# A hybrid transformer block with convolution, self-attention, cross-attention and feed-forward

A Trainium2 kernel in Tile, and a series of changes to it. Each change is traced through the code, then its result is given.

The kernel keeps activations with features on the 128 partitions and streams weights from DRAM in halves of 256-column chunks. `split` turns a half into a rounded leading part, copied by ScalarE, and a residual, subtracted on VectorE or GpSimd; `rows` then adds three partial products into one PSUM bank, clearing its status bits only at the first matmul. The depthwise convolution is cut into steps held by the generators `on_v` and `on_g`, and `convolve` draws them between the projections at a priority value raised by 1500. The printed PSUM tags are `mm`, `s` and `pt` with two banks each and `o` and `s0` with one. Semaphores follow from tracked reads and writes of tiles, while `behind` and `in_line` add ordering edges inside one engine's queue.

## The kernel

This version passes the check below. Parts that the changes do not touch are left out, as marked.

~~~python
import math
from contextlib import ExitStack
from itertools import chain, islice
import concourse.bass as bass
import concourse.tile as tile
from concourse import mybir
from concourse._compat import with_exitstack
F32 = mybir.dt.float32
F32R = mybir.dt.float32r
AF = mybir.ActivationFunctionType
ALU = mybir.AluOpType
AX = mybir.AxisListType
P = 128
D = 1024
S = 256
NB = D // P
HEADS = 16
GROUPS = 4
HD = 64
TAPS = 31
PAD = TAPS - 1
D_FF = 2816
NF = D_FF // P
BUCKETS = 32
MAX_DIST = 128
EPS = 1e-6
BIG = 1e30
NCMP = 15
MIX = 6
ON_G = 16
FIRST, PERIODS, AFTER, LEFT = 6, (6, 7, 5, 5, 6, 5, 4, 2), 2, 2
WARM = 10
FAST, STEPS = 7, (7, 0, 1, 2, 8, 3, 4, 5, 6)
CHUNKS = (
# ... lines 35 to 41 left out
CHUNK_AT = {n: i for i, n in enumerate(CHUNKS)}
POOLED = CHUNKS[CHUNK_AT["u3"]:CHUNK_AT["gc0"]]
PP_GMIX, PP_GX, PP_GF, PP_GO, PP_LG, PP_LB, PP_DB = (NB * i for i in range(7))
PP_DW = 7 * NB
PP_POS = PP_DW + NB * TAPS
PP_SOP = PP_POS + 32
PP_W2K = PP_SOP + 32
PP_W2V = PP_W2K + P
PP_END = PP_W2V + HD
CP_ID, CP_CM, CP_HM = 0, P, P + 2
CP_GS = CP_HM + 8
CP_END = CP_GS + 3 * HEADS
# ... lines 54 to 66 left out
def _groups():
    far = [S - 1 - (16 * n + 31) for n in range(16)]
    rows = [(_buckets()[d] + 1 if d >= 0 else 0) + 1 for d in far]
    groups, n = [], 0
    while n < 16:
        m = n
        while m < 16 and sum(rows[n:m + 1]) <= P:
            m += 1
        groups.append(list(range(n, m)))
        n = m
    return rows, groups
CROWS, CGROUPS = _groups()
RT_CB = 512
RT_END = RT_CB + 16 * HEADS
@with_exitstack
def tile_hybrid_block(
    ctx: ExitStack,
    tc: tile.TileContext,
    xt: bass.AP,
    memt: bass.AP,
    wst: bass.AP,
    wgn: bass.AP,
    wfo: bass.AP,
    gfo: bass.AP,
    w1: bass.AP,
    pp: bass.AP,
    cp: bass.AP,
    rel: bass.AP,
    cb: bass.AP,
    out: bass.AP,
):
    nc = tc.nc
    PSUM = bass.MemoryType.PSUM
    sb = ctx.enter_context(tc.tile_pool(name="sb", bufs=1))
    mmp = ctx.enter_context(tc.tile_pool(name="mmp", bufs=2, space=PSUM))
    axp = ctx.enter_context(tc.tile_pool(name="axp", bufs=1, space=PSUM))
    drp = ctx.enter_context(tc.tile_pool(name="drp", bufs=1, space=bass.MemoryType.DRAM))
    def long(name, slot, shape=(P, NB, S), dt=F32):
        return sb.tile(list(shape), dt, tag=f"L{slot}", name=name)
    def longs(names, slots, dt=F32R):
        return [long(n, i, dt=dt) for n, i in zip(names, slots)]
    def twin(name, dt=F32R, at=0):
        t = sb.tile([P, 2 * NB * S + 128], dt, tag="LL", name=name)[:, at:at + 2 * NB * S].rearrange("p (c k s) -> p c k s", c=2, k=NB)
        return t, t[:, 0], t[:, 1]
    def small(name, shape, dt=F32, tag=None, bufs=1):
        return sb.tile(shape, dt, tag=tag or name, name=name, bufs=bufs)
    def bank(name):
        four.append(0)
        if "s" in four[0] and len(four) % 2:
            return axp.tile([P, 2, S], F32, tag="s", name=name, bufs=2)
        return mmp.tile([P, 2, S], F32, tag="mm", name=name)
    four = ["s"]
    def aux(name, shape, tag, bufs):
        return axp.tile(shape, F32, tag=tag, name=name, bufs=bufs)
    def f(ap):
        return ap.bitcast(F32)
# ... lines 123 to 129 left out
    nc.vector.memset(eps_t[:, 1:2], 256.0 * EPS)
    def roots(at):
        return nc.scalar.activation(table[:, at:at + 1], eps_t[:, 0:1], AF.Sqrt)
    ident = cpt[:, CP_ID:CP_ID + P]
    eps1, eps256 = eps_t[:, 0:1], eps_t[:, 1:2]
    def col(base, j):
        return ppt[:, base + j:base + j + 1]
    def split(w, shape, name):
        if name in apart:
            hi = apart[name]()[:, 64:].rearrange("p (k c) -> p k c", k=shape[1])
        else:
            hi = small(f"{name}h", shape, F32R, tag="whi", bufs=5)
        if name in apart:
            lo = aparts[name]().rearrange("p (k c) -> p k c", k=shape[1])
        else:
            lo = small(f"{name}l", shape, F32R, tag="wlo", bufs=5)
        n = 2 if name == "k1_0" else shape[1]
        with behind(*first.get(name, ())):
            copies = [nc.scalar.activation(hi[:, at:at + n], w[:, at:at + n], AF.Copy) for at in range(0, shape[1], n)]
            eng = nc.gpsimd if name[:-2] in POOLED else nc.vector
            for at in range(0, shape[1], n):
                low = eng.tensor_tensor(out=lo[:, at:at + n], in0=w[:, at:at + n], in1=f(hi[:, at:at + n]), op=ALU.subtract)
        splits[name] = copies[-1], low
        return hi, lo
    first, splits, apart = {}, {}, {}
    aparts = {}
    def set_apart(name, tag, low=None):
        pair = []
        def hi():
            pair.append(sb.tile([P, 1024 + 64 if low else 2 * 1024 + 112], F32R, tag=tag, name=f"{name}h"))
            return pair[0][:, 0:1024 + 64]
        def lo():
            if low:
                return sb.tile([P, 1024 + 112], F32R, tag=low, name=f"{name}l")[:, 112:]
            return pair[0][:, 1024 + 112:]
        apart[name], aparts[name] = hi, lo
    set_apart("k3_0", "L14", "L10")
    set_apart("xq1_0", "LL")
# ... lines 168 to 171 left out
    def behind(*marks):
        stack = ExitStack()
        for m in marks:
            stack.enter_context(tc.issue_after(m.ins))
        return stack
    loads, held = {}, {}
    def ahead(name, slot, pieces=(4, 4)):
        w = held[name] = long(f"{name}w", slot, (P, NB, 256))
        at = 0
        for n in pieces:
            nc.sync.dma_start(w[:, at:at + n], wst[CHUNK_AT[name]][:, at:at + n])
            at += n
    def raw(name, i):
        if name in held:
            return held[name][:, 4 * i:4 * i + 4]
        w = small(f"{name}_{i}", [P, 4, 256], tag="w", bufs=4)
        loads[f"{name}_{i}"] = nc.sync.dma_start(w, wst[CHUNK_AT[name]][:, 4 * i:4 * i + 4])
        return w
    def halved(name, i):
        return split(raw(name, i), [P, 4, 256], f"{name}_{i}")
    def half(src, name):
        if name in held:
            w = held[name]
        else:
            w = small(name, list(src.shape), tag="w", bufs=4)
        nc.sync.dma_start(w, src)
        return split(w, list(src.shape), name)
    def product(o, wh, wl, xh, xl, start, stop):
        nc.tensor.matmul(o, lhsT=wh, rhs=xh, start=start, stop=False)
        nc.tensor.matmul(o, lhsT=wh, rhs=xl, start=False, stop=False)
        nc.tensor.matmul(o, lhsT=wl, rhs=xh, start=False, stop=stop)
    last = []
    def in_line():
        return behind(*last)
    def rows(ps, w, x, i, nat=False, line=True):
        for row, (wi, xi) in enumerate(((0, 0), (0, 1), (1, 0))):
            for b in range(2):
                cs = slice(b * P, b * P + P)
                for k in range(4):
                    kb = 4 * i + k
                    lhsT, rhs = (x[xi][:, kb, cs], w[wi][:, k]) if nat else (w[wi][:, k, cs], x[xi][:, kb])
                    with in_line() if line else ExitStack():
                        mm = nc.tensor.matmul(ps[:, b], lhsT=lhsT, rhs=rhs, start=row + b + kb == 0, stop=kb == NB - 1 and row == 2 and b == 1)
            if line:
                last[:] = [mm]
            yield
    def sweep(*args, **kw):
        for _ in rows(*args, **kw):
            pass
    in_order = CHUNKS[CHUNK_AT["kc"]:CHUNK_AT["pw0"]]
    def gemm(name, x, nat=False):
        ps = bank(f"ps_{name}")
        for i in range(2):
            sweep(ps, halved(name, i), x, i, nat, name in in_order)
        return ps
    def gemm_nat(name, x):
        return gemm(name, x, True)
    def whole(name, x):
        ps = bank(f"ps_{name}")
        for i in range(2):
            w = raw(name, i)
            for k in range(4):
                kb = 4 * i + k
                for b in range(2):
                    cs = slice(b * P, b * P + P)
                    mm = nc.tensor.matmul(ps[:, b], lhsT=w[:, k, cs], rhs=x[:, kb], start=kb + b == 0, stop=kb == NB - 1 and b == 1)
        last[:] = [mm]
        return ps
    def by_halves(names, x):
        pss = [mmp.tile([P, 2, S], F32, tag="mm", name=f"ps_{n}") if j < 2 else aux(f"ps_{n}", [P, 2, S], "s", 2)
               for j, n in enumerate(names)]
        for i in range(2):
            for n, ps in zip(names, pss):
                sweep(ps, halved(n, i), x, i, line=False)
                if i:
                    yield n, ps
    def part(hi, lo, src):
        copy = nc.scalar.activation(hi, src, AF.Copy)
        low = nc.vector.tensor_tensor(out=lo, in0=src, in1=f(hi), op=ALU.subtract)
        return copy, low
    def folded(a, eng):
        n = a.shape[1]
        while n > 1:
            n //= 2
            eng.tensor_tensor(out=a[:, 0:n], in0=a[:, 0:n], in1=a[:, n:2 * n], op=ALU.add)
        return a[:, 0]
    def newton(v, name):
# ... lines 259 to 268 left out
        return g
    def rnorm(sq, name, scale=1.0, tag="o"):
        ps = aux(f"rn_{name}", [P, 2, 2], tag, 1)
        sqs = sq if isinstance(sq, list) else [sq]
# ... lines 273 to 283 left out
    def spread(r, name, tag="o"):
        ps = aux(f"sp_{name}", [P, S], tag, 1)
        for tb in range(2):
            nc.tensor.matmul(ps[:, tb * P:tb * P + P], lhsT=r[:, tb:tb + 1].to_broadcast([P, P]), rhs=ident,
                             start=True, stop=True)
        return ps
    warm = aux("warm", [P, P], "o", 1)
    for _ in range(WARM):
        nc.tensor.matmul(warm, lhsT=ones, rhs=ones, start=True, stop=True)
    memh, meml, hh, hl, kxh, kxl = longs(("memh", "meml", "hh", "hl", "kxh", "kxl"), range(6))
    mem, h = (memh, meml), (hh, hl)
    mem_t, hf = longs(("mem_t", "hf"), (6, 9), F32)
    _, xt_t, sq = twin("xtsq", F32)
    w = held["k0"] = long("k0w", 10, (P, NB, 256))
    for at in range(0, NB, 2):
        eng = nc.sync if at == 4 else nc.scalar
        eng.dma_start(mem_t[:, at:at + 2], memt[:, at:at + 2])
        nc.sync.dma_start(w[:, at:at + 2], wst[CHUNK_AT["k0"]][:, at:at + 2])
    ahead("k1", 14, (2, 2, 4))
    for i in range(2):
        nc.sync.dma_start(xt_t[:, 4 * i:4 * i + 4], xt[:, 4 * i:4 * i + 4])
    nc.sync.dma_start(cpt, cp)
    nc.sync.dma_start(ppt, pp)
    for name, slot in (("k2", 12), ("k3", 11), ("u0", 13)):
        ahead(name, slot)
    roots(0)
    small("gap", [P, 16])
    def kx(j):
        ps = gemm(f"k{j}", mem) if j else whole("k0", mem_t)
        with behind(*first["x3"] if j > 1 else ()):
            part(kxh[:, 2 * j:2 * j + 2], kxl[:, 2 * j:2 * j + 2], ps[:])
    kx(0)
    for i in range(2):
        hs = slice(4 * i, 4 * i + 4)
        part(memh[:, hs], meml[:, hs], mem_t[:, hs])
    kx(1)
    for i in range(2):
# ... lines 321 to 326 left out
    for i in range(4):
        hs = slice(2 * i, 2 * i + 2)
        for kb in (2 * i, 2 * i + 1):
            vec = nc.vector.scalar_tensor_tensor(out=hf[:, kb], in0=xt_t[:, kb], scalar=col(PP_GMIX, kb),
                                                 in1=r1, op0=ALU.mult, op1=ALU.mult)
        first[f"x{i}"] = part(hh[:, hs], hl[:, hs], hf[:, hs])
        if i == 2:
            first["k3_1"] = first["x0"][0], vec
    for name, i in (("u0_0", 2), ("u0_1", 3), ("u1_0", 3), ("u1_1", 3)):
        first[name] = first[f"x{i}"]
    for j in range(2, 4):
        kx(j)
    vp = [small(f"vt{j}", [P, 2, PAD + S], tag="vt", bufs=4) for j in range(NB // 2)]
    vt = [vp[j // 2][:, j % 2] for j in range(NB)]
    for j in range(NB // 2):
        nc.vector.memset(vp[j][:, :, :PAD], 0.0)
    yt = long("yt", 6)
    def product_of(j, t, to):
        for i in range(2):
            nc.scalar.activation(to[:, i], vt[j + i][:, t:t + S], AF.Identity, scale=col(PP_DW + TAPS * (j + i), t),
                                 bias=col(PP_DB, j + i) if t == 0 else 0.0)
    def taps_v(j, ts, out):
        acc = aux(f"yp{j}", [P, 2, S], "pt", 2)
        product_of(j, ts[0], acc)
        for n, t in enumerate(ts[1:]):
            to = out if t == ts[-1] else acc
            if n % 3 == 2:
                pr = small(f"vw{j}_{t}", [P, 2, S], tag="vw", bufs=4)
                product_of(j, t, pr)
                nc.vector.tensor_tensor(out=to, in0=acc, in1=pr, op=ALU.add)
                yield
                continue
            for i in range(2):
                nc.vector.scalar_tensor_tensor(out=to[:, i], in0=vt[j + i][:, t:t + S], scalar=col(PP_DW + TAPS * (j + i), t),
                                               in1=acc[:, i], op0=ALU.mult, op1=ALU.add)
                yield
    def taps_g(j, ts):
        y = yt[:, j:j + 2]
        for t in ts:
            pr = y if t == 0 else small(f"vw{j}_{t}", [P, 2, S], tag="vw", bufs=4)
            for i in range(2):
                v, w = vt[j + i][:, t:t + S], col(PP_DW + TAPS * (j + i), t)
                if t % MIX == MIX - 1:
                    nc.gpsimd.tensor_scalar(out=pr[:, i], in0=v, scalar1=w, scalar2=0.0, op0=ALU.mult, op1=ALU.add)
                else:
                    nc.scalar.activation(pr[:, i], v, AF.Identity, scale=w, bias=col(PP_DB, j + i) if t == 0 else 0.0)
            if t > 0:
                nc.gpsimd.tensor_tensor(out=y, in0=y, in1=pr, op=ALU.add)
            yield
    def joined(j, other):
        nc.gpsimd.tensor_tensor(out=yt[:, j:j + 2], in0=yt[:, j:j + 2], in1=other, op=ALU.add)
        yield
    part67 = small("part67", [P, 2, S], tag="pr", bufs=4)
    taps = range(TAPS)
    def by_turns(a, b, alone):
        yield from islice(a, alone)
        for _ in a:
            yield
            yield next(b, None)
        yield from b
    on_v = chain(by_turns(taps_v(0, taps, yt[:, 0:2]), taps_v(2, taps, yt[:, 2:4]), 18),
                 by_turns(taps_v(4, taps, yt[:, 4:6]), taps_v(6, taps[ON_G:], part67), 0))
    on_g = chain(taps_g(6, taps[:ON_G]), joined(6, part67))
    def convolve(n_v, n_g, *marks):
        here = tc.cur_priority
        tc.cur_priority = here + 1500
        with behind(*marks):
            for _ in range(n_v):
                next(on_v, None)
            for _ in range(n_g):
                next(on_g, None)
        tc.cur_priority = here
# ... lines 399 to 423 left out
    line = drp.tile([HEADS, 8, 384], F32, name="line")
    nc.sync.dma_start(line, rel_sb.unsqueeze(1).to_broadcast([HEADS, 8, 384]))
    row = line[:]
    def bias_of(hp):
        t = small(f"nb{hp}", [P, 2, S], tag="nb", bufs=2)
        for k in range(2):
            nc.sync.dma_start(t[:, k], bass.AP(tensor=row.tensor, offset=row.offset + 8 * 384 * (2 * hp + k) + P - 1,
                                               ap=[[384 - 16, 8], [-1, 16], [1, S]]))
        return t
    w1t = long("w1t", 14, (P, 2, 16, HD))
    with behind(loads["u7_1"]):
        nc.sync.dma_start(w1t, w1)
    zz = small("zz", [P, 2, 4 * 64], tag="pr", bufs=4)
    nc.vector.memset(zz, 0.0)
    zins = long("zins", 13, (P, 2, 16, GROUPS, 16))
    for kv, name in enumerate(("kc", "vc")):
        ps = gemm(name, h)
        zin = zins[:, kv]
        nc.vector.memset(zin[:, :, :, NCMP:], 0.0)
        for odd in range(2):
            for lo, g in ((0, 0), (64, 1)):
                at = (PP_POS if lo == 64 * odd else PP_SOP) + 16 * kv
                view = ps[lo:lo + 64, :, odd:S]
                vec = nc.vector.tensor_tensor(
                    out=zin[64 * odd:64 * odd + 64, :, g::2, 0:NCMP],
                    in0=bass.AP(tensor=view.tensor, offset=view.offset, ap=[list(view.ap[0]), [2, 16], [S, 2], [16, NCMP]]),
                    in1=ppt[lo:lo + 64, at:at + 16].unsqueeze(2).unsqueeze(3).to_broadcast([64, 16, 2, NCMP]), op=ALU.add)
        convolve(8, 1, vec)
    kcp = small("kcp", [P, GROUPS, 2, 16], F32R)
    vcs = small("vcs", [P, 2, HD], tag="sg", bufs=3)
    vals = long("vals", 12, (P, 2, HEADS * HD))
    vcm = vals[:, 0].rearrange("p (h d) -> p h d", h=HEADS)
    vst = vals[:, 1].rearrange("p (t b c) -> p t b c", t=2, b=2)
    def hidden():
        z_ps = aux("z_ps", [P, 64], "o", 1)
        for l in range(16):
            for kv in range(2):
                nc.tensor.matmul(z_ps[HD * kv:HD * kv + HD], lhsT=w1t[:, kv, l], rhs=zins[:, kv, l].rearrange("p g n -> p (g n)"),
                                 start=l == 0, stop=l == 15)
        zs = small("zs", [P, 64], tag="zs", bufs=2)
        nc.scalar.activation(zs, z_ps, AF.Sigmoid)
        nc.vector.tensor_tensor(out=zz[:HD, 0, :64], in0=z_ps[:HD], in1=zs[:HD], op=ALU.mult)
        nc.vector.tensor_tensor(
            out=zz[HD:, 1].rearrange("p (g r n) -> p g r n", g=GROUPS, r=4),
            in0=z_ps[HD:].rearrange("p (g n) -> p g n", g=GROUPS).unsqueeze(2).to_broadcast([HD, GROUPS, 4, 16]),
            in1=zs[HD:].rearrange("p (g n) -> p g n", g=GROUPS).unsqueeze(2).to_broadcast([HD, GROUPS, 4, 16]), op=ALU.mult)
    def compressed():
        kc_ps = aux("kc_ps", [P, GROUPS, 16], "s0", 1)
        nc.tensor.matmul(kc_ps, lhsT=ppt[:, PP_W2K:PP_W2K + P], rhs=zz[:, 0, :64].rearrange("p (g n) -> p g n", g=GROUPS),
                         start=True, stop=True)
        part(kcp[:, :, 0], kcp[:, :, 1], kc_ps[:])
        vc_ps = aux("vc_ps", [P, 2, HD], "o", 1)
        for i in range(2):
            nc.tensor.matmul(vc_ps[:, i], lhsT=zz[:, 1, i * P:i * P + P], rhs=ppt[:, PP_W2V:PP_W2V + HD],
                             start=True, stop=True)
        nc.scalar.activation(vcs, vc_ps, AF.Copy)
    qt = twin("qt")[1:]
    for j in range(4):
        ps = gemm(f"q{j}", h)
        q0, q1 = ([qt[j // 2][:, 4 * (j % 2) + 2 * b + k] for b in range(2)] for k in range(2))
        for b in range(2):
            nc.scalar.activation(q0[b][0:64], ps[0:64, b], AF.Copy, scale=-0.125)
            act = nc.scalar.activation(q1[b][64:128], ps[64:128, b], AF.Copy, scale=-0.125)
        for b in range(2):
            nc.vector.scalar_tensor_tensor(out=q0[b][64:128], in0=ps[0:64, b], scalar=-0.125, in1=f(q0[b][0:64]),
                                           op0=ALU.mult, op1=ALU.subtract)
            vec = nc.vector.scalar_tensor_tensor(out=q1[b][0:64], in0=ps[64:128, b], scalar=-0.125, in1=f(q1[b][64:128]),
                                                 op0=ALU.mult, op1=ALU.subtract)
        convolve(8, 2, act, vec)
        with behind(*last):
            if j == 0:
                hidden()
            elif j == 2:
                compressed()
    kdh, kdl = (long(n, i, (P, GROUPS, 2, S), F32R) for n, i in (("kdh", 10), ("kdl", 14)))
    for br, name in enumerate(("ks", "kw")):
        ps = gemm(name, h)
        for lo, g in ((0, 0), (64, 1)):
            for to in (lo, 64 - lo):
                act = nc.scalar.activation(kdh[to:to + 64, g::2, br], ps[lo:lo + 64], AF.Copy)
        for lo, g in ((0, 0), (64, 1)):
            for to in (lo, 64 - lo):
                vec = nc.vector.tensor_tensor(out=kdl[to:to + 64, g::2, br], in0=ps[lo:lo + 64],
                                              in1=f(kdh[lo:lo + 64, g::2, br]), op=ALU.subtract)
        convolve(6, 1, act, vec)
    for br, name in enumerate(("vs", "vw")):
        ps = gemm_nat(name, h)
        act = nc.scalar.activation(vst[:, :, br], ps, AF.Copy)
        convolve(10, 1, act, splits[name + "_1"][1])
    ng = 3 * HEADS
    wg = small("wg", [P, NB, 64])
    nc.sync.dma_start(wg, wgn)
    g_ps = aux("g_ps", [P, S], "s0", 1)
    for kb in range(NB):
        nc.tensor.matmul(g_ps[64 * (kb % 2):64 * (kb % 2) + 64], lhsT=wg[:, kb], rhs=hf[:, kb], start=kb < 2, stop=kb >= NB - 2)
    sgn = small("sgn", [P, S], tag="sg", bufs=3)
    igd = small("igd", [P, HEADS, 2, 2])
    igc = small("igc", [P, 2, HEADS])
    convolve(8 * TAPS, TAPS, nc.scalar.activation(sgn, g_ps, AF.Copy))
    sga, sgc = longs(("sga", "sgc"), (11, 13), F32)
    ysum = small("ysum", [P, 2, S], tag="vw", bufs=4)
    def layer_norm_sum():
        nc.gpsimd.tensor_tensor(out=ysum, in0=yt[:, 0:2], in1=yt[:, 2:4], op=ALU.add)
        for j in (6, 4):
            nc.gpsimd.tensor_tensor(out=ysum, in0=ysum, in1=yt[:, j:j + 2], op=ALU.add)
        return folded(ysum, nc.gpsimd)
    def layer_norm_squares(total):
        mu = aux("mu", [P, S], "o", 1)
        nc.tensor.matmul(mu, lhsT=ones, rhs=total, start=True, stop=True)
        ssum = small("ssum", [P, 2, S], tag="vw", bufs=4)
        for j in range(0, NB, 2):
            js = slice(j, j + 2)
            nc.vector.tensor_tensor(out=yt[:, js], in0=yt[:, js], in1=mu.unsqueeze(1).to_broadcast([P, 2, S]),
                                    op=ALU.subtract)
            if j == 0:
                nc.scalar.activation(ssum, yt[:, js], AF.Square)
            else:
                sq2 = small(f"sq2_{j}", [P, 2, S], tag="vt", bufs=4)
                nc.scalar.activation(sq2, yt[:, js], AF.Square)
                nc.vector.tensor_tensor(out=ssum, in0=ssum, in1=sq2, op=ALU.add)
        return folded(ssum, nc.vector)
    def layer_norm_scale(r):
        rl = small("rl", [P, S], tag="sg", bufs=3)
        nc.scalar.activation(rl, spread(r, "l"), AF.Copy)
        for j in range(0, NB, 2):
            js = slice(j, j + 2)
            nc.vector.tensor_tensor(out=yt[:, js], in0=yt[:, js], in1=rl.unsqueeze(1).to_broadcast([P, 2, S]), op=ALU.mult)
    def gate(j, few=iter(())):
        ps = bank(f"ps_ga{j}")
        for i in range(2):
            for _ in rows(ps, halved(f"ga{j}", i), h, i):
                for _ in range(3):
                    next(few, None)
        return nc.scalar.activation(sga[:, 2 * j:2 * j + 2], ps, AF.Copy if j == 3 else AF.Sigmoid)
    sums = small("sums", [P, HEADS, 2, 2])
    sumc = small("sumc", [P, 2, HEADS])
    mins = small("mins", [P, HEADS, 2, 2])
    def qh(hd, qb):
        return qt[hd // 8][:, hd % 8, qb * P:qb * P + P]
    def compressed_scores():
        for qb in range(2):
            cs_ps = aux(f"cs_ps{qb}", [P, HEADS, 2, 16], "s", 2)
            for hd in range(HEADS):
                with in_line():
                    last[:] = [nc.tensor.matmul(cs_ps[:, hd], lhsT=qh(hd, qb), rhs=kcp[:, hd // 4], start=True, stop=True)]
                yield
            for i in range(2):
                nc.vector.tensor_tensor(out=nsc[:, qb], in0=cs_ps[:, :, i], in1=nsc[:, qb], op=ALU.add)
    few = compressed_scores()
    four[0] = ""
    gate(0, few)
    gate(1, few)
    for _ in few:
        pass
    gt_ps = aux("gt_ps", [P, 2, ng], "o", 1)
    for tb in range(2):
        nc.tensor.matmul(gt_ps[:, tb], lhsT=sgn[:, tb * P:tb * P + P], rhs=cpt[:, CP_GS:CP_GS + ng], start=tb == 0, stop=tb == 1)
    sgt = small("sgt", [P, 2, ng], tag="sg", bufs=3)
    nc.scalar.activation(sgt, gt_ps, AF.Sigmoid)
    nc.vector.reciprocal(igc, sgt[:, :, 0:HEADS])
    vec = nc.vector.reciprocal(igd.rearrange("p h t b -> p t b h"),
                               sgt[:, :, HEADS:3 * HEADS].rearrange("p t (b h) -> p t b h", b=2))
    hm = cpt[:, CP_HM:CP_HM + 8].unsqueeze(2).to_broadcast([P, 8, HD])
    with behind(vec):
        for i in range(2):
            nc.vector.tensor_tensor(out=vcm[:, 8 * i:8 * i + 8], in0=vcs[:, i].unsqueeze(1).to_broadcast([P, 8, HD]), in1=hm,
                                    op=ALU.mult)
    mark = gate(2)
    def compressed_weights(*marks):
        mc = small("mc", [P, 2, HEADS])
        with behind(*marks, mins_of[1]):
            nc.vector.tensor_reduce(out=mc, in_=nsc, axis=AX.X, op=ALU.min)
            nc.vector.tensor_tensor(out=nsc, in0=nsc, in1=mc.unsqueeze(3).to_broadcast([P, 2, HEADS, 16]), op=ALU.subtract)
            with behind(copies[0]):
                nc.scalar.activation(nsc, nsc, AF.Exp, scale=-1.0)
            nc.vector.tensor_reduce(out=sumc, in_=nsc, axis=AX.X, op=ALU.add)
            nc.vector.scalar_tensor_tensor(out=sumc, in0=sumc, scalar=1e-30, in1=igc, op0=ALU.max, op1=ALU.mult)
            nc.vector.reciprocal(sumc, sumc)
            nc.vector.tensor_tensor(out=sumc, in0=sumc, in1=cpt[:, CP_CM:CP_CM + 2].unsqueeze(2).to_broadcast([P, 2, HEADS]), op=ALU.mult)
            nc.vector.tensor_tensor(out=nsc, in0=nsc, in1=sumc.unsqueeze(3).to_broadcast([P, 2, HEADS, 16]), op=ALU.mult)
    def heads_of(hp):
        return 2 * hp, 2 * hp + 1
    def scores(hp):
        g = hp // 2
        nbp = bias_of(hp)
        s0 = aux(f"s0_{hp}", [P, 2, 2, P], "s0", 1)
        p0 = small(f"p0_{hp}", [P, 2, 2, P], tag="p0", bufs=2)
        s1s, p1 = [], []
        def later_half(hd):
            s1 = aux(f"s1_{hd}", [P, 2, S], "s", 2)
            with in_line():
                for i, t in enumerate((kdh, kdl)):
                    mm = nc.tensor.matmul(s1, lhsT=qh(hd, 1), rhs=t[:, g].rearrange("p b t -> p (b t)"), start=i == 0, stop=i == 1)
            last[:] = [mm]
            s1s.append(s1)
        later_half(2 * hp)
        for k, hd in enumerate(heads_of(hp)):
            with in_line():
                for i, t in enumerate((kdh, kdl)):
                    mm = nc.tensor.matmul(s0[:, k], lhsT=qh(hd, 0), rhs=t[:, g, :, 0:P], start=i == 0, stop=i == 1)
        last[:] = [mm]
        later_half(2 * hp + 1)
        for k, hd in enumerate(heads_of(hp)):
            for br in range(2):
                red = nc.vector.tensor_tensor_reduce(out=p0[:, k, br], in0=s0[:, k, br], in1=nbp[:, k, P:S], scale=1.0, scalar=3e38,
                                                     op0=ALU.add, op1=ALU.min, accum_out=mins[:, hd, 0, br:br + 1])
        for k, hd in enumerate(heads_of(hp)):
            p1.append(small(f"p1_{hd}", [P, 2, S], tag="pr", bufs=4))
            for br in range(2):
                with behind(red):
                    low = nc.vector.tensor_tensor_reduce(out=p1[k][:, br], in0=s1s[k][:, br], in1=nbp[:, k], scale=1.0, scalar=3e38,
                                                   op0=ALU.add, op1=ALU.min, accum_out=mins[:, hd, 1, br:br + 1])
        mins_of.append(low)
        if hp == 1:
            first["gc2_1"] = red,
        return p0, p1
    def weights(hp, p0, p1, *late):
        exp = []
        for qb in range(2):
# ... lines 643 to 660 left out
    def turned(name, srcs):
        ps = aux(f"pt_{name}", [P, 4, P], *(("pt", 2) if name[0] == "a" else ("s0", 1)))
        with in_line():
            for i, src in enumerate(srcs):
                mm = nc.tensor.transpose(ps[:, i], src, ident)
        last[:] = [mm]
        t = small(f"ptt_{name}", [P, 4, P], tag="vt" if name[0] == "a" else "vw", bufs=4)
        copies.append(nc.scalar.activation(t, ps, AF.Copy))
        return t
# ... lines 670 to 694 left out
    def gated(g, o_ps):
        gs = slice(2 * g, 2 * g + 2)
        nc.vector.tensor_tensor(out=sga[:, gs], in0=o_ps, in1=sga[:, gs], op=ALU.mult)
# ... lines 698 to 716 left out
    def rest(n):
        for _ in range(n):
            next(work)
# ... lines 720 to 761 left out
    def pw(j):
        js = slice(2 * j, 2 * j + 2)
        nc.vector.tensor_tensor(out=sgc[:, js], in0=gemm(f"pw{j}", (zh, zl)), in1=sgc[:, js], op=ALU.mult)
# ... lines 765 to 822 left out
    def first_queries():
        pss = [bank(f"ps_xq{j}") for j in range(2)]
        for i in range(2):
            for j, ps in enumerate(pss):
                sweep(ps, halved(f"xq{j}", i), xg, i)
        return pss
    def cross_queries(j):
        ps = pss[j] if j < 2 else gemm(f"xq{j}", xg)
        queries[j] = [small(f"xq{c}{j}", [P, 2 * S + 48], F32R, tag="vt", bufs=4)[:, 48:].rearrange("p (d s) -> p d s", d=2) for c in "hl"]
        marks = part(queries[j][0][:], queries[j][1][:], ps[:])
        if j == 1:
            first["xo0_0"] = first["xo0_1"] = marks
        if j == 0:
            first["xq3_1"] = marks
# ... lines 837 to 862 left out
    def cross_output(j):
        o_ps = aux(f"xo_ps{j}", [P, 2, S], ("o", "s0")[j % 2], 1)
        for xi, yi in ((0, 0), (1, 0), (0, 1)):
            for db in range(2):
                cs = slice(256 * j + db * P, 256 * j + db * P + P)
                for mb in range(2):
                    mm = nc.tensor.matmul(o_ps[:, db], lhsT=(vxh, vxl)[xi][:, mb, cs], rhs=(pxh, pxl)[yi][:, 2 * j + mb],
                                          start=xi + yi + db + mb == 0, stop=yi + db + mb == 3)
        last[:] = [mm]
        js = slice(2 * j, 2 * j + 2)
        part(oxh[:, js], oxl[:, js], o_ps[:])
# ... lines 874 to 887 left out
    cross_output(3)
    def later_half(names, x):
        pss = [bank(f"ps_{n}") if j < 2 else aux(f"ps_{n}", [P, 2, S], "s", 2) for j, n in enumerate(names)]
        parts = {}
        for n, ps in zip(names, pss):
            for i in range(2):
                parts[n, i] = halved(n, i)
                if i == 0 or n == names[-1]:
                    with behind(*tail_mark) if n == names[0] else ExitStack():
                        sweep(ps, parts[n, i], x, i, line=False)
            if n == names[2]:
                for ks in ((0, 1), (2, 3)):
                    for m, qs in zip(names[:3], pss):
                        for row, (wi, xi) in enumerate(((0, 0), (0, 1), (1, 0))):
                            for b in range(2):
                                cs = slice(b * P, b * P + P)
                                for k in ks:
                                    nc.tensor.matmul(qs[:, b], lhsT=parts[m, 1][wi][:, k, cs], rhs=x[xi][:, 4 + k], start=False,
                                                     stop=k == 3 and row == 2 and b == 1)
                        if ks[1] == 3:
                            yield m, qs
        yield names[-1], pss[-1]
# ... lines 910 to 920 left out
    def left_sums(i, a, b):
        sd = small(f"sd{i}", [P, 4, P], tag="pr", bufs=4)
        lo, hi = slice(0, P), slice(P, S)
        for n, x, y, op in ((0, a[:, hi], b[:, hi], ALU.add), (1, a[:, lo], a[:, hi], ALU.subtract),
                            (2, sd[:, 0], a[:, lo], ALU.subtract), (3, b[:, lo], sd[:, 2], ALU.subtract)):
            nc.vector.tensor_tensor(out=sd[:, n], in0=x, in1=y, op=op)
        k = 2 * i
        part(uh[k // 6][:, k % 6, hi], ul[k // 6][:, k % 6, hi], sd[:, 0])
        part(sums_of[0][i], sums_of[1][i], sd[:, 1:4])
    def residual_first():
        banks = [[aux(f"fo{c}_{tb}", [P, 512], t, n) for tb, (t, n) in enumerate(ts)]
                 for c, ts in enumerate(((("pt", 2), ("pt", 2)), (("o", 1), ("s0", 1))))]
        for c in range(2):
            for tb in range(2):
                for k in range(4):
                    nc.tensor.matmul(banks[c][tb][:, k * P:k * P + P], lhsT=x2[:, 4 * c + k, tb * P:tb * P + P], rhs=ident,
                                     is_transpose=True, start=k == 0, stop=False)
        return banks
    raw_of, dif_of = {}, {}
    def pair_raw(i):
        r = raw_of[i] = long(f"for{i}", (14, 9)[i % 2], (P, 4, 512))
        for c in range(2):
            nc.sync.dma_start(r[:, 2 * c:2 * c + 2], wfo[c, :, 2 * i:2 * i + 2])
    early = []
    def early_blocks():
        r = raw_of[0]
        for n, tags in ((0, ("nb", "nb")), (1, ("nsc", "wg")), (3, ("vw", "vw"))):
            hi, lo = (small(f"foe{c}{n}", [P, 512], F32R, tag=t, bufs={"nb": 2, "vw": 4}.get(t, 1)) for c, t in zip("hl", tags))
            part(hi[:], lo[:], r[:, n])
            early.append((hi, lo))
    def pair_sums(i):
        r = raw_of[i]
        t = dif_of[i] = long(f"fot{i}", (10, 0)[i % 2], (P, 4, 512))
        for n, x, y in ((slice(0, 2), r[:, 2:4], r[:, 0:4:2]), (2, r[:, 3], t[:, 0]), (3, r[:, 1], t[:, 2])):
            nc.vector.tensor_tensor(out=t[:, n], in0=x, in1=y, op=ALU.subtract)
# ... lines 956 to 987 left out
    def plain_raw(i, c):
        w = small(f"fo{c}_{i}", [P, 2, 512], tag="w", bufs=4)
        nc.sync.dma_start(w, wfo[c, :, 2 * i:2 * i + 2])
        return split(w, [P, 2, 512], f"fo{c}_{i}")
    def u_of(kb, tb):
        return [u[kb // 6][:, kb % 6, tb * P:tb * P + P] for u in (uh, ul)]
    def three(o, t, w, start=False, stop=False, cs=wide):
        for n, (x, y) in enumerate(((0, 0), (1, 0), (0, 1))):
            mm = nc.tensor.matmul(o[:, cs], lhsT=t[x], rhs=w[y][:, cs], start=start and n == 0, stop=stop and n == 2)
        return mm
    def of(pair, k):
        return [w[:, k] for w in pair]
    def plain(c, tb, ws, i, stop=False, cs=wide, to=None):
        for k in range(2):
            mm = three(accs[c][tb] if to is None else to, u_of(2 * i + k, tb), of(ws[c], k),
                       to is not None and i == ends[0] and k == 0, stop and k == 1, cs)
        return mm
    def fast_step(i):
# ... lines 1006 to 1020 left out
        if not shared:
            shared[:] = ([mmp.tile([P, 512], F32, tag="mm", name=f"fos{n}") for n in range(2)]
# ... lines 1023 to 1050 left out
    def total(tb, c, ps, cs=wide):
        nc.vector.tensor_tensor(out=xs[:, tb, c, cs], in0=ps[:, cs], in1=xs[:, tb, c, cs], op=ALU.add)
    def square(tb, c, cs, at):
        nc.scalar.activation(p1[:, cs], xs[:, tb, c, cs], AF.Square, accum_out=ss[:, tb, at:at + 1])
    def gained(tb, c, cs):
        return (nc.vector if c else nc.gpsimd).tensor_tensor(out=x3[:, tb, c, cs], in0=xs[:, tb, c, cs], in1=gf[:, c, cs], op=ALU.mult)
    def root(tb, at):
        nc.scalar.activation(rr[:, tb:tb + 1], ss[:, tb, at:at + 1], AF.Sqrt, scale=1.0 / D, bias=ss[:, tb, 0:1])
        r = rr[:, tb:tb + 1]
        nc.vector.reciprocal(r, r)
        return r
    def to_dram(eng, tb, c):
        eng.dma_start(out[tb * P:tb * P + P, 512 * c:512 * c + 512], x3[:, tb, c])
    def mean(tb, *more):
        nc.vector.tensor_scalar(out=ss[:, tb, 0:1], in0=ss[:, tb, 0:1], scalar1=1.0 / D, scalar2=EPS, op0=ALU.mult, op1=ALU.add)
# ... lines 1066 to 1099 left out
    nc.vector.tensor_scalar(out=both[:, 384:1024], in0=both[:, 384:1024], scalar1=r, scalar2=None, op0=ALU.mult)
    nc.scalar.activation(both[:, 0:384], both[:, 0:384], AF.Copy, scale=r)
    to_dram(nc.scalar, 1, 0)
    to_dram(nc.sync, 1, 1)
_OUTS = [((S, D), "float32")]
def kernel(**inputs):
    import numpy as _np
    import concourse.bacc as _bacc
    import concourse.tile as _tile
    from concourse import mybir as _mybir
    from concourse.bass_utils import run_bass_kernel_spmd as _run
    x = {n: _np.asarray(v) for n, v in inputs.items()}
    def rows(w):
        return w.reshape(-1, P, w.shape[-1]).transpose(1, 0, 2)
    def feat(v):
        return v.reshape(NB, P).T
    win, xkv, fin = rows(x["w_in"][0]), rows(x["xkv_w"][0]), rows(x["ffn_in_w"][0])
    pw, wo, xq, xo = (rows(x[n][0]) for n in ("conv_pw_w", "w_out", "xq_w", "xo_w"))
    def two(w, a, b):
        return _np.concatenate([w[:, :, a:a + P], w[:, :, b:b + P]], axis=2)
    src = {}
    for j in range(4):
        c = slice(256 * j, 256 * j + 256)
        src[f"k{j}"], src[f"v{j}"] = xkv[:, :, :D][:, :, c], xkv[:, :, D:][:, :, c]
        src[f"q{j}"] = win[:, :, 2048:3072][:, :, c]
        src[f"gc{j}"], src[f"ga{j}"] = win[:, :, 4656:5680][:, :, c], win[:, :, 5680:6704][:, :, c]
        src[f"pw{j}"], src[f"wo{j}"], src[f"xq{j}"], src[f"xo{j}"] = pw[:, :, c], wo[:, :, c], xq[:, :, c], xo[:, :, c]
    for j in range(8):
        src[f"u{j}"] = two(win, P * j, D + P * j)
    for i, n in enumerate(("kc", "vc", "ks", "vs", "kw", "vw")):
        src[n] = win[:, :, 3072 + 256 * i:3328 + 256 * i]
    for j in range(NF):
        src[f"f{j}"] = two(fin, P * j, D_FF + P * j)
# ... lines 1133 to 1159 left out
    for i in range(383):
# ... lines 1161 to 1163 left out
        else:
            rel[BUCKETS, P + i] = BIG
    cb = _np.zeros((P, len(CGROUPS), S), x["x"].dtype)
    for i, ns in enumerate(CGROUPS):
        at = 0
        for n in ns:
            mask = at + CROWS[n] - 1
            rel[at:mask, RT_CB + HEADS * n:RT_CB + HEADS * n + HEADS] = x["rel_bias"][:CROWS[n] - 1]
            rel[mask, RT_CB + HEADS * n:RT_CB + HEADS * n + HEADS] = 1.0
            for q in range(S):
                d = q - (16 * n + 31)
                if n < NCMP and d >= 0:
                    cb[at + bucket[d], i, q] = -1.0
                else:
                    cb[mask, i, q] = BIG
            at = mask + 1
    ins = {
        "xt": rows(x["x"][0].T), "memt": rows(x["mem"][0].T), "wst": wst, "wgn": _np.pad(win[:, :, 4608:4656], ((0, 0), (0, 0), (0, 16))),
        "wfo": wfo, "gfo": gfo, "w1": w1, "pp": pp, "cp": cp, "rel": rel, "cb": cb,
    }
    nc = _bacc.Bacc("TRN2", target_bir_lowering=False, num_devices=1, dynamic_dma_scratch_size=1024)
    arrays, args = {}, []
    for name, a in ins.items():
        a = _np.ascontiguousarray(a)
        arrays[f"in_{name}_dram"] = a
        args.append(nc.dram_tensor(f"in_{name}_dram", a.shape, _mybir.dt.from_np(a.dtype), kind="ExternalInput").ap())
    for i, (shape, dtype) in enumerate(_OUTS):
        dt = _mybir.dt.from_np(_np.dtype(dtype))
        args.append(nc.dram_tensor(f"out_{i}_dram", shape, dt, kind="ExternalOutput").ap())
    with _tile.TileContext(nc, schedule_with_timeline_sim=True) as tc:
        tile_hybrid_block(tc, *args)
    r = _run(nc, [arrays], core_ids=[0])
    got = r.results[0]["out_0_dram"]
    return _np.ascontiguousarray(got.reshape(1, S, D))
~~~

## The check

Each version is built for the chip and then run in the instruction-level simulator with its race detector on. The run must end, and the outputs must be finite and agree with the reference within bounds. A version can fail by a data race (a PSUM bank conflict among them), a semaphore race, a deadlock, NaN or inf, wrong values, a read of memory that it has not written, or a refusal by the build. The simulator fills memory that was never written with NaN and refuses most reads of bytes that still belong to an earlier tile. Tile gives a tile its slot at its first write; tiles of one tag take their slots in the order in which the code first writes them, while other ready work may be reordered; a deadlock over slots is found when the kernel is built.

## Change 1, to the kernel above

This one passes the check and is taken as given; a later change starts from it.

~~~diff
--- before.py
+++ after.py
@@ -84,6 +84,7 @@
     tc: tile.TileContext,
     xt: bass.AP,
     memt: bass.AP,
+    wk: bass.AP,
     wst: bass.AP,
     wgn: bass.AP,
     wfo: bass.AP,
@@ -297,9 +298,11 @@
     w = held["k0"] = long("k0w", 10, (P, NB, 256))
     for at in range(0, NB, 2):
         eng = nc.sync if at == 4 else nc.scalar
-        eng.dma_start(mem_t[:, at:at + 2], memt[:, at:at + 2])
-        nc.sync.dma_start(w[:, at:at + 2], wst[CHUNK_AT["k0"]][:, at:at + 2])
-    ahead("k1", 14, (2, 2, 4))
+        eng.dma_start(mem_t[:, at:at + 2], memt[at // 2])
+        nc.sync.dma_start(w[:, at:at + 2], wk[at // 2])
+    w = held["k1"] = long("k1w", 14, (P, NB, 256))
+    for at in range(0, NB, 2):
+        nc.sync.dma_start(w[:, at:at + 2], wk[(NB + at) // 2])
     for i in range(2):
         nc.sync.dma_start(xt_t[:, 4 * i:4 * i + 4], xt[:, 4 * i:4 * i + 4])
     nc.sync.dma_start(cpt, cp)
@@ -448,7 +451,7 @@
                     out=zin[64 * odd:64 * odd + 64, :, g::2, 0:NCMP],
                     in0=bass.AP(tensor=view.tensor, offset=view.offset, ap=[list(view.ap[0]), [2, 16], [S, 2], [16, NCMP]]),
                     in1=ppt[lo:lo + 64, at:at + 16].unsqueeze(2).unsqueeze(3).to_broadcast([64, 16, 2, NCMP]), op=ALU.add)
-        convolve(8, 1, vec)
+        convolve(10, 1, vec)
     kcp = small("kcp", [P, GROUPS, 2, 16], F32R)
     vcs = small("vcs", [P, 2, HD], tag="sg", bufs=3)
     vals = long("vals", 12, (P, 2, HEADS * HD))
@@ -489,7 +492,7 @@
                                            op0=ALU.mult, op1=ALU.subtract)
             vec = nc.vector.scalar_tensor_tensor(out=q1[b][0:64], in0=ps[64:128, b], scalar=-0.125, in1=f(q1[b][64:128]),
                                                  op0=ALU.mult, op1=ALU.subtract)
-        convolve(8, 2, act, vec)
+        convolve(10, 2, act, vec)
         with behind(*last):
             if j == 0:
                 hidden()
@@ -505,11 +508,11 @@
             for to in (lo, 64 - lo):
                 vec = nc.vector.tensor_tensor(out=kdl[to:to + 64, g::2, br], in0=ps[lo:lo + 64],
                                               in1=f(kdh[lo:lo + 64, g::2, br]), op=ALU.subtract)
-        convolve(6, 1, act, vec)
+        convolve(7, 1, act, vec)
     for br, name in enumerate(("vs", "vw")):
         ps = gemm_nat(name, h)
         act = nc.scalar.activation(vst[:, :, br], ps, AF.Copy)
-        convolve(10, 1, act, splits[name + "_1"][1])
+        convolve(2 * TAPS * br, 3 - 3 * br, act, splits[name + "_1"][1])
     ng = 3 * HEADS
     wg = small("wg", [P, NB, 64])
     nc.sync.dma_start(wg, wgn)
@@ -519,7 +522,7 @@
     sgn = small("sgn", [P, S], tag="sg", bufs=3)
     igd = small("igd", [P, HEADS, 2, 2])
     igc = small("igc", [P, 2, HEADS])
-    convolve(8 * TAPS, TAPS, nc.scalar.activation(sgn, g_ps, AF.Copy))
+    convolve(0, 2, nc.scalar.activation(sgn, g_ps, AF.Copy))
     sga, sgc = longs(("sga", "sgc"), (11, 13), F32)
     ysum = small("ysum", [P, 2, S], tag="vw", bufs=4)
     def layer_norm_sum():
@@ -555,6 +558,7 @@
                 for _ in range(3):
                     next(few, None)
         return nc.scalar.activation(sga[:, 2 * j:2 * j + 2], ps, AF.Copy if j == 3 else AF.Sigmoid)
+    gate(0)
     sums = small("sums", [P, HEADS, 2, 2])
     sumc = small("sumc", [P, 2, HEADS])
     mins = small("mins", [P, HEADS, 2, 2])
@@ -1111,6 +1115,8 @@
     x = {n: _np.asarray(v) for n, v in inputs.items()}
     def rows(w):
         return w.reshape(-1, P, w.shape[-1]).transpose(1, 0, 2)
+    def by_twos(w):
+        return w.reshape(P, NB // 2, 2, w.shape[-1]).transpose(1, 0, 2, 3)
     def feat(v):
         return v.reshape(NB, P).T
     win, xkv, fin = rows(x["w_in"][0]), rows(x["xkv_w"][0]), rows(x["ffn_in_w"][0])
@@ -1178,7 +1184,8 @@
                     cb[mask, i, q] = BIG
             at = mask + 1
     ins = {
-        "xt": rows(x["x"][0].T), "memt": rows(x["mem"][0].T), "wst": wst, "wgn": _np.pad(win[:, :, 4608:4656], ((0, 0), (0, 0), (0, 16))),
+        "xt": rows(x["x"][0].T), "memt": by_twos(rows(x["mem"][0].T)),
+        "wk": _np.concatenate([by_twos(src["k0"]), by_twos(src["k1"])]), "wst": wst, "wgn": _np.pad(win[:, :, 4608:4656], ((0, 0), (0, 0), (0, 16))),
         "wfo": wfo, "gfo": gfo, "w1": w1, "pp": pp, "cp": cp, "rel": rel, "cb": cb,
     }
     nc = _bacc.Bacc("TRN2", target_bir_lowering=False, num_devices=1, dynamic_dma_scratch_size=1024)
~~~

## Change 2, to the kernel above

~~~diff
--- before.py
+++ after.py
@@ -146,9 +146,8 @@
         n = 2 if name == "k1_0" else shape[1]
         with behind(*first.get(name, ())):
             copies = [nc.scalar.activation(hi[:, at:at + n], w[:, at:at + n], AF.Copy) for at in range(0, shape[1], n)]
-            eng = nc.gpsimd if name[:-2] in POOLED else nc.vector
             for at in range(0, shape[1], n):
-                low = eng.tensor_tensor(out=lo[:, at:at + n], in0=w[:, at:at + n], in1=f(hi[:, at:at + n]), op=ALU.subtract)
+                low = nc.vector.tensor_tensor(out=lo[:, at:at + n], in0=w[:, at:at + n], in1=f(hi[:, at:at + n]), op=ALU.subtract)
         splits[name] = copies[-1], low
         return hi, lo
     first, splits, apart = {}, {}, {}
@@ -218,7 +217,7 @@
     def sweep(*args, **kw):
         for _ in rows(*args, **kw):
             pass
-    in_order = CHUNKS[CHUNK_AT["kc"]:CHUNK_AT["pw0"]]
+    in_order = CHUNKS[CHUNK_AT["ks"]:CHUNK_AT["pw0"]]
     def gemm(name, x, nat=False):
         ps = bank(f"ps_{name}")
         for i in range(2):
@@ -341,24 +340,18 @@
     for j in range(NB // 2):
         nc.vector.memset(vp[j][:, :, :PAD], 0.0)
     yt = long("yt", 6)
-    def product_of(j, t, to):
-        for i in range(2):
-            nc.scalar.activation(to[:, i], vt[j + i][:, t:t + S], AF.Identity, scale=col(PP_DW + TAPS * (j + i), t),
-                                 bias=col(PP_DB, j + i) if t == 0 else 0.0)
     def taps_v(j, ts, out):
-        acc = aux(f"yp{j}", [P, 2, S], "pt", 2)
-        product_of(j, ts[0], acc)
-        for n, t in enumerate(ts[1:]):
-            to = out if t == ts[-1] else acc
-            if n % 3 == 2:
-                pr = small(f"vw{j}_{t}", [P, 2, S], tag="vw", bufs=4)
-                product_of(j, t, pr)
-                nc.vector.tensor_tensor(out=to, in0=acc, in1=pr, op=ALU.add)
-                yield
-                continue
+        acc = [aux(f"yp{j + i}", [P, S], "pt", 2) for i in range(2)]
+        for t in ts:
             for i in range(2):
-                nc.vector.scalar_tensor_tensor(out=to[:, i], in0=vt[j + i][:, t:t + S], scalar=col(PP_DW + TAPS * (j + i), t),
-                                               in1=acc[:, i], op0=ALU.mult, op1=ALU.add)
+                k = j + i
+                v, w = vt[k][:, t:t + S], col(PP_DW + TAPS * k, t)
+                if t == ts[0]:
+                    nc.vector.tensor_scalar(out=acc[i], in0=v, scalar1=w, scalar2=col(PP_DB, k) if t == 0 else 0.0,
+                                            op0=ALU.mult, op1=ALU.add)
+                else:
+                    nc.vector.scalar_tensor_tensor(out=out[:, i] if t == ts[-1] else acc[i], in0=v, scalar=w,
+                                                   in1=acc[i], op0=ALU.mult, op1=ALU.add)
                 yield
     def taps_g(j, ts):
         y = yt[:, j:j + 2]
~~~

The change moves all weight-residual subtractions to the vector engine, starts `in_order` at ks, and rewrites `taps_v` to accumulate on that engine in two `pt` tiles per call. Two things are to be checked: whether the interleaved `taps_v` calls can all obtain their `pt` slots, and whether the kc, vc and q matmuls, traced outside `in_line`, keep each bank's starting matmul first.

Each `taps_v` call now owns two tiles, `acc = [aux(f"yp{j + i}", [P, S], "pt", 2) for i in range(2)]`, and tag `pt` has two slots. `by_turns` draws 18 steps of `taps_v(0, ...)` first, so `yp0` and `yp1` take both. The first write of `yp2` then waits, but every later step of `taps_v(0, ...)` reads only `vt`, the `ppt` columns and its own `acc`. Those steps stay ready, reach t = 30 and free both slots. `yp2`, `yp3`, `yp4`, `yp6`, `yp5` and `yp7` are first written in that order; each is a chain of its own, made of the steps of one `i`, so each waits only on earlier tiles. The steps number 124 + 124 = 248, which `convolve(8 * TAPS, TAPS, ...)` covers.

In `rows`, `start=row + b + kb == 0` marks one of 48 matmuls. The Trainium skill, "PSUM — Partial Sum Buffer", says that such a matmul clears the whole bank's bits on the quadrants written; the others overwrite where the bit is clear and add where it is set. All 48 write the one tile `ps`, and tracked accesses to one bank of a tensor stay in traced order. The edges of `in_line()` came on top of that order, so the starting matmul stays first without them.

Verdict: it passes the check.

Result: the version passed the check.

## Change 3, to the kernel above

~~~diff
--- before.py
+++ after.py
@@ -608,21 +608,17 @@
         nbp = bias_of(hp)
         s0 = aux(f"s0_{hp}", [P, 2, 2, P], "s0", 1)
         p0 = small(f"p0_{hp}", [P, 2, 2, P], tag="p0", bufs=2)
-        s1s, p1 = [], []
-        def later_half(hd):
-            s1 = aux(f"s1_{hd}", [P, 2, S], "s", 2)
-            with in_line():
-                for i, t in enumerate((kdh, kdl)):
-                    mm = nc.tensor.matmul(s1, lhsT=qh(hd, 1), rhs=t[:, g].rearrange("p b t -> p (b t)"), start=i == 0, stop=i == 1)
-            last[:] = [mm]
-            s1s.append(s1)
-        later_half(2 * hp)
-        for k, hd in enumerate(heads_of(hp)):
-            with in_line():
-                for i, t in enumerate((kdh, kdl)):
-                    mm = nc.tensor.matmul(s0[:, k], lhsT=qh(hd, 0), rhs=t[:, g, :, 0:P], start=i == 0, stop=i == 1)
+        s1s = [aux(f"s1_{hd}", [P, 2, S], "s", 2) for hd in heads_of(hp)]
+        p1 = []
+        def against(t, k, qb, rows=slice(0, P), **kw):
+            o, keys = (s1s[k].rearrange("p b t -> p (b t)"), t[rows, g].rearrange("p b t -> p (b t)")) if qb else (s0[:, k], t[rows, g, :, 0:P])
+            return nc.tensor.matmul(o, lhsT=qh(2 * hp + k, qb)[rows], rhs=keys, **kw)
+        with in_line():
+            for k, qb in ((0, 1), (0, 0), (1, 0), (1, 1)):
+                against(kdh, k, qb, start=qb == 1 or k == 0, stop=False)
+            for k, qb in ((0, 1), (1, 0), (1, 1), (0, 0)):
+                mm = against(kdl, k, qb, slice(64 * k, 64 * k + 64), start=False, stop=qb == 1 or k == 0)
         last[:] = [mm]
-        later_half(2 * hp + 1)
         for k, hd in enumerate(heads_of(hp)):
             for br in range(2):
                 red = nc.vector.tensor_tensor_reduce(out=p0[:, k, br], in0=s0[:, k, br], in1=nbp[:, k, P:S], scale=1.0, scalar=3e38,
~~~

The change puts the score matmuls of a head pair into one `in_line` block and contracts each `kdl` product over only 64 partitions, chosen by head parity. Two things are to be checked: whether rows `64 * k` to `64 * k + 64` of `qt` hold the leading part of that head's query, and whether matmuls from different row halves never write the `s0` bank at the same time.

For an even head, `q0[b][0:64]` receives the rounded query and `q0[b][64:128]` its residual; for an odd head, `q1[b][64:128]` receives the rounded query. `qh(2 * hp + k, qb)` has the parity of `k`, so rows `64 * k` to `64 * k + 64` are the leading part. `kdl` holds the same values in both halves, through `for to in (lo, 64 - lo)`. Only residual times residual is dropped, so this place holds.

`s0` is `[P, 2, 2, P]` in fp32, 512 values per partition, one whole bank. In the `kdl` loop, (1, 0) contracts partitions 64–127 into `s0[:, 1]`, (1, 1) follows into `s1s[1]`, and (0, 0) contracts partitions 0–63 into `s0[:, 0]`. Both writes into `s0` cover 256 columns on all four quadrants. `in_line()` ties the block only to the matmul before it, and no semaphore wait stands between the two.

The Trainium skill, "PSUM — Partial Sum Buffer", states that different row tiles must not access one bank and quadrant together and that software must synchronise them. Disjoint columns do not help, so the two writes race.

Verdict: it fails with a data race.

Result: the version failed with a data race.

~~~text
PsumBankConflict: PSUM bank conflict (core 0): PE WRITE(s0_0_2228) and the earlier PE WRITE(s0_0_2228) both use PSUM bank 7, partitions 0-31, and nothing orders them: the earlier instruction is PE instruction #1276 and engine PE is only synchronized with PE instructions through #1212. PSUM collision: two Tensor Engine matmuls from different row tiles (stationary operands at SBUF partitions 64 and 0, tiling mode 64x128) write the same PSUM bank quadrant (partitions 0-127 and 0-127) without ordering. The PE array runs different row tiles of one tiling mode concurrently; on trn2 this is NRT error 1004 (PSUM_COLLISION) at 4 or more fp32 columns per matmul and silently wrong sums at 1-2 columns. Order the two with a semaphore wait, or put them on different banks. (neuron-cc's scheduler fences such pairs, in a pass concourse does not run; Tile serializes the accesses to each PSUM bank.)
[cut]
~~~

## Change 4, on top of change 2

~~~diff
--- before.py
+++ after.py
@@ -601,21 +601,19 @@
         nbp = bias_of(hp)
         s0 = aux(f"s0_{hp}", [P, 2, 2, P], "s0", 1)
         p0 = small(f"p0_{hp}", [P, 2, 2, P], tag="p0", bufs=2)
-        s1s, p1 = [], []
-        def later_half(hd):
-            s1 = aux(f"s1_{hd}", [P, 2, S], "s", 2)
-            with in_line():
-                for i, t in enumerate((kdh, kdl)):
-                    mm = nc.tensor.matmul(s1, lhsT=qh(hd, 1), rhs=t[:, g].rearrange("p b t -> p (b t)"), start=i == 0, stop=i == 1)
-            last[:] = [mm]
-            s1s.append(s1)
-        later_half(2 * hp)
-        for k, hd in enumerate(heads_of(hp)):
-            with in_line():
-                for i, t in enumerate((kdh, kdl)):
-                    mm = nc.tensor.matmul(s0[:, k], lhsT=qh(hd, 0), rhs=t[:, g, :, 0:P], start=i == 0, stop=i == 1)
+        s1s = [aux(f"s1_{hd}", [P, 2, S], "s", 2) for hd in heads_of(hp)]
+        p1 = []
+        def against(t, k, qb, rows=slice(0, P), **kw):
+            o, keys = (s1s[k].rearrange("p b t -> p (b t)"), t[rows, g].rearrange("p b t -> p (b t)")) if qb else (s0[:, k], t[rows, g, :, 0:P])
+            return nc.tensor.matmul(o, lhsT=qh(2 * hp + k, qb)[rows], rhs=keys, **kw)
+        with in_line():
+            for k, qb in ((0, 1), (0, 0), (1, 0), (1, 1)):
+                against(kdh, k, qb, start=qb == 1 or k == 0, stop=False)
+            for k in range(2):
+                against(kdl, k, 0, start=False, stop=k == 1)
+            for k in range(2):
+                mm = against(kdl, k, 1, slice(64 * k, 64 * k + 64), start=False, stop=True)
         last[:] = [mm]
-        later_half(2 * hp + 1)
         for k, hd in enumerate(heads_of(hp)):
             for br in range(2):
                 red = nc.vector.tensor_tensor_reduce(out=p0[:, k, br], in0=s0[:, k, br], in1=nbp[:, k, P:S], scale=1.0, scalar=3e38,
~~~

The change groups a head pair's score matmuls in one `in_line` block, keeping full-height `kdl` products for `s0` and using 64 partitions for those into `s1s`. Two things are to be checked: whether the chosen rows pair the query's leading part with `kdl` for both parities, and whether the two half-height matmuls write different PSUM banks whenever they can overlap.

`heads_of(hp)` gives `2 * hp` for `k` = 0 and the odd head for `k` = 1. The q loop puts the scaled, rounded query into `q0[b][0:64]` for even heads and `q1[b][64:128]` for odd ones, with the residual in the other half. `slice(64 * k, 64 * k + 64)` therefore selects 0–63 and 64–127, the leading rows each time, against the copy of `kdl` kept in that half. The missing product is residual by residual.

The half-height matmuls are the last two: `k` = 0 writes `s1s[0]` and `k` = 1 writes `s1s[1]`. Each tile is 512 fp32 wide, a full bank, and both live until their `tensor_tensor_reduce` reads, so they hold the two `s` slots and two different banks. Every matmul into `s0` spans all 128 rows. The next pair can write an `s` slot only after VectorE has read it.

The flags agree. `s0` is started once, at (0, 0); (1, 0) finds clear bits and overwrites; the `kdl` products add. Each `s1s` tile is started by its own `kdh` product.

Verdict: it passes the check.

Result: the version passed the check.

## Change 5, on top of change 1

~~~diff
--- before.py
+++ after.py
@@ -512,7 +512,7 @@
     for br, name in enumerate(("vs", "vw")):
         ps = gemm_nat(name, h)
         act = nc.scalar.activation(vst[:, :, br], ps, AF.Copy)
-        convolve(2 * TAPS * br, 3 - 3 * br, act, splits[name + "_1"][1])
+        convolve(12, 1, act, splits[name + "_1"][1])
     ng = 3 * HEADS
     wg = small("wg", [P, NB, 64])
     nc.sync.dma_start(wg, wgn)
@@ -522,7 +522,7 @@
     sgn = small("sgn", [P, S], tag="sg", bufs=3)
     igd = small("igd", [P, HEADS, 2, 2])
     igc = small("igc", [P, 2, HEADS])
-    convolve(0, 2, nc.scalar.activation(sgn, g_ps, AF.Copy))
+    convolve(8 * TAPS, TAPS, nc.scalar.activation(sgn, g_ps, AF.Copy))
     sga, sgc = longs(("sga", "sgc"), (11, 13), F32)
     ysum = small("ysum", [P, 2, S], tag="vw", bufs=4)
     def layer_norm_sum():
@@ -558,7 +558,6 @@
                 for _ in range(3):
                     next(few, None)
         return nc.scalar.activation(sga[:, 2 * j:2 * j + 2], ps, AF.Copy if j == 3 else AF.Sigmoid)
-    gate(0)
     sums = small("sums", [P, HEADS, 2, 2])
     sumc = small("sumc", [P, 2, HEADS])
     mins = small("mins", [P, HEADS, 2, 2])
~~~

The change sets the `convolve` counts after vs and vw to `12, 1`, restores the `8 * TAPS, TAPS` call after `sgn`, and removes the earlier `gate(0)` call. Two things are to be checked: whether `part67` and all of `yt` are written before `joined` and `layer_norm_sum` read them, and whether the `mm` and `s` tiles are first written in an order their slots can serve.

`on_v` has 200 steps: a full `taps_v` yields 50 times, and each `by_turns` gives 100. `part67` takes 24 yields, every second step of the second hundred, so it is complete at step 148, and `yt[:, 4:6]` at step 199. `on_g` reaches `joined` at its 17th step. The printed calls before `sgn` ask it for 2 + 8 + 2 + 2 = 14. `convolve(8 * TAPS, TAPS, ...)` then draws 248 times from `on_v` before its loop over `on_g`. `joined` is thus traced behind a finished `part67`, and `ysum` is formed from `yt` blocks already written.

With the early `gate(0)` gone, `four[0] = ""` precedes every gate, so `ps_ga0`, `ps_ga1` and `ps_ga2` take `mm` slots in that order. The third needs the first's slot, freed by the activation that ends `gate(0, few)`. `cs_ps0` and `cs_ps1` take the two `s` slots after projection banks whose evacuations were traced earlier. Their 32 matmuls read only `qt` and `kcp`, and the two gates offer 18 draws each. Every wait points to earlier work, so no circle forms.

Verdict: it passes the check.

Result: the version passed the check.

## Change 6, on top of change 5

~~~diff
--- before.py
+++ after.py
@@ -565,7 +565,7 @@
         return qt[hd // 8][:, hd % 8, qb * P:qb * P + P]
     def compressed_scores():
         for qb in range(2):
-            cs_ps = aux(f"cs_ps{qb}", [P, HEADS, 2, 16], "s", 2)
+            cs_ps = aux(f"cs_ps{qb}", [P, HEADS, 2, 16], "pt", 2)
             for hd in range(HEADS):
                 with in_line():
                     last[:] = [nc.tensor.matmul(cs_ps[:, hd], lhsT=qh(hd, qb), rhs=kcp[:, hd // 4], start=True, stop=True)]
@@ -573,11 +573,7 @@
             for i in range(2):
                 nc.vector.tensor_tensor(out=nsc[:, qb], in0=cs_ps[:, :, i], in1=nsc[:, qb], op=ALU.add)
     few = compressed_scores()
-    four[0] = ""
-    gate(0, few)
     gate(1, few)
-    for _ in few:
-        pass
     gt_ps = aux("gt_ps", [P, 2, ng], "o", 1)
     for tb in range(2):
         nc.tensor.matmul(gt_ps[:, tb], lhsT=sgn[:, tb * P:tb * P + P], rhs=cpt[:, CP_GS:CP_GS + ng], start=tb == 0, stop=tb == 1)
@@ -591,7 +587,11 @@
         for i in range(2):
             nc.vector.tensor_tensor(out=vcm[:, 8 * i:8 * i + 8], in0=vcs[:, i].unsqueeze(1).to_broadcast([P, 8, HD]), in1=hm,
                                     op=ALU.mult)
-    mark = gate(2)
+    convolve(0, TAPS, splits["ga1_0"][0])
+    four[0] = ""
+    mark = gate(2, few)
+    for _ in few:
+        pass
     def compressed_weights(*marks):
         mc = small("mc", [P, 2, HEADS])
         with behind(*marks, mins_of[1]):
~~~

The change moves `cs_ps` to tag `pt`, removes the `gate(0, few)` call, draws the compressed scores during `gate(1, few)` and `gate(2, few)`, and adds a `convolve` call between them. Two things are to be checked: whether every block of `sga` is written before `gated` reads it, and whether the `yp` accumulators release their `pt` slots without waiting on work queued behind `cs_ps`.

`gate(j)` ends in `nc.scalar.activation(sga[:, 2 * j:2 * j + 2], ps, ...)`, so each call writes two of the eight blocks. The version it starts from calls `gate(0, few)`, `gate(1, few)` and `gate(2)`. The diff deletes the first and keeps `gate(1, few)` and `gate(2, few)`, which write blocks 2–3 and 4–5. `sga[:, 0:2]`, 2 × 256 fp32 or 2 KiB per partition, has lost its writer. `gated(0, o_ps)` reads it as `in1=sga[:, gs]` with `gs` = 0:2. `sga` lies in slot `L11`, which `("k3", 11)` filled earlier, so those bytes still belong to earlier tiles.

The `pt` slots are not the obstacle. `convolve(8 * TAPS, TAPS, ...)` has already exhausted `on_v`, 200 steps, and `on_g`, 17 steps, so `convolve(0, TAPS, splits["ga1_0"][0])` traces nothing. The `yp` tiles are accumulated by ScalarE and VectorE from `vt`, and need no matmul queued behind `cs_ps`.

The read in `gated` therefore takes bytes that are no gate values; on a chip old contents of the slot would multiply the attention output.

Verdict: it reads memory that it has not written, or goes out of bounds.

Result: the version read memory that it had not written, or went out of bounds.

~~~text
RuntimeError: Attempt to read data for sbuf tensor sga_1987 (id: 224) accessed memory that's potentially conflicting with
  - k3w_115 (line 106, id: 23)
  - ks_0h_1612 (line 160, id: 181)
~~~

## Change 7, to the kernel above

~~~diff
--- before.py
+++ after.py
@@ -608,21 +608,19 @@
         nbp = bias_of(hp)
         s0 = aux(f"s0_{hp}", [P, 2, 2, P], "s0", 1)
         p0 = small(f"p0_{hp}", [P, 2, 2, P], tag="p0", bufs=2)
-        s1s, p1 = [], []
-        def later_half(hd):
-            s1 = aux(f"s1_{hd}", [P, 2, S], "s", 2)
-            with in_line():
-                for i, t in enumerate((kdh, kdl)):
-                    mm = nc.tensor.matmul(s1, lhsT=qh(hd, 1), rhs=t[:, g].rearrange("p b t -> p (b t)"), start=i == 0, stop=i == 1)
-            last[:] = [mm]
-            s1s.append(s1)
-        later_half(2 * hp)
-        for k, hd in enumerate(heads_of(hp)):
-            with in_line():
-                for i, t in enumerate((kdh, kdl)):
-                    mm = nc.tensor.matmul(s0[:, k], lhsT=qh(hd, 0), rhs=t[:, g, :, 0:P], start=i == 0, stop=i == 1)
+        s1s = [aux(f"s1_{hd}", [P, 2, S], "s", 2) for hd in heads_of(hp)]
+        p1 = []
+        def against(t, k, qb, rows=slice(0, P), **kw):
+            o, keys = (s1s[k].rearrange("p b t -> p (b t)"), t[rows, g].rearrange("p b t -> p (b t)")) if qb else (s0[:, k], t[rows, g, :, 0:P])
+            return nc.tensor.matmul(o, lhsT=qh(2 * hp + k, qb)[rows], rhs=keys, **kw)
+        with in_line():
+            for k, qb in ((0, 1), (0, 0), (1, 0), (1, 1)):
+                against(kdh, k, qb, start=qb == 1 or k == 0, stop=False)
+            for k in range(2):
+                against(kdl, k, 0, start=False, stop=k == 1)
+            for k in range(2):
+                mm = against(kdl, k, 1, slice(64 * k, 64 * k + 64), start=False, stop=True)
         last[:] = [mm]
-        later_half(2 * hp + 1)
         for k, hd in enumerate(heads_of(hp)):
             for br in range(2):
                 red = nc.vector.tensor_tensor_reduce(out=p0[:, k, br], in0=s0[:, k, br], in1=nbp[:, k, P:S], scale=1.0, scalar=3e38,
~~~

The change issues all score matmuls of a head pair in one `in_line` block, with `kdl` applied at full height into `s0` and over 64 partitions into `s1s`. Two things are to be checked: whether the omitted `kdl` rows meet only the query's residual part for both heads, and whether the `s` and `s0` slots can all be held by the block without a cyclic wait.

`kdh` and `kdl` carry the same group in partitions 0–63 and 64–127, because both are written `for to in (lo, 64 - lo)`. Even heads hold the rounded query in rows 0–63, odd heads in rows 64–127, and the opposite half holds what rounding removed. With `slice(64 * k, 64 * k + 64)`, the omitted rows are 64–127 for `k` = 0 and 0–63 for `k` = 1. These meet only the query's residual, so only residual by residual is lost, as `product` already omits it.

The block first writes `s1s[0]`, then `s0`, then `s1s[1]`: two tiles on the two `s` slots and one on the single `s0` slot. Its eight matmuls read `qh`, `kdh` and `kdl` and wait for no reader of their own outputs. The deleted lines first wrote the three tiles in the same order, and in the printed code a slot still occupied belongs to an earlier tile, whose reads were traced before this block and need none of its results.

The single start in `s0` is (0, 0), so (1, 0) overwrites on clear bits. The two half-height matmuls land in separate `s` banks. Nothing waits in a circle and no bank is shared between row halves.

Verdict: it passes the check.

Result: the version passed the check.

## Change 8, to the kernel above

~~~diff
--- before.py
+++ after.py
@@ -555,6 +555,7 @@
                 for _ in range(3):
                     next(few, None)
         return nc.scalar.activation(sga[:, 2 * j:2 * j + 2], ps, AF.Copy if j == 3 else AF.Sigmoid)
+    gate(0)
     sums = small("sums", [P, HEADS, 2, 2])
     sumc = small("sumc", [P, 2, HEADS])
     mins = small("mins", [P, HEADS, 2, 2])
@@ -562,7 +563,7 @@
         return qt[hd // 8][:, hd % 8, qb * P:qb * P + P]
     def compressed_scores():
         for qb in range(2):
-            cs_ps = aux(f"cs_ps{qb}", [P, HEADS, 2, 16], "s", 2)
+            cs_ps = aux(f"cs_ps{qb}", [P, HEADS, 2, 16], "pt", 2)
             for hd in range(HEADS):
                 with in_line():
                     last[:] = [nc.tensor.matmul(cs_ps[:, hd], lhsT=qh(hd, qb), rhs=kcp[:, hd // 4], start=True, stop=True)]
~~~

The change adds a `gate(0)` call before the compressed scores, keeping the later `gate(0, few)`, and allocates `cs_ps` under tag `pt` instead of `s`. Two things are to be checked: whether `sga` holds the right gate values after both calls have written its first blocks, and whether `cs_ps` can get `pt` slots from the `yp` accumulators without a cyclic wait.

`gate(0)` takes a bank, loads the two `ga0` halves through `raw`, splits them and runs 48 matmuls against `h`. The later `gate(0, few)` repeats this with new `w`, `whi` and `wlo` tiles and a new bank. Each ends in the Sigmoid activation into `sga[:, 0:2]`. The two writes hit one tile and are tracked, so the second lands after the first with the same values. `gated`, which multiplies `sga` in place, needs `o_ps` from the attention that follows. The blocks therefore hold the proper gates.

In tag `pt` the first writes come as `yp0`, `yp2`, `yp4`, `yp6`, `cs_ps0`, `cs_ps1`, over two slots. All 200 `on_v` steps have been traced once `convolve(8 * TAPS, TAPS, ...)` returns, ahead of `compressed_scores`. Those steps use ScalarE and VectorE on `vt` and `ppt`; the `vw` slots, shared with `taps_g`, are released by VectorE and GpSimd additions. None reads a score. `cs_ps` is 16 × 2 × 16 = 512 fp32, one bank, and its matmuls read `qt` and `kcp`. The scores wait on the accumulators and never the reverse, so there is no circle.

Verdict: it passes the check.

Result: the version passed the check.
